# A change to a kernel

A Trainium2 kernel in Tile for eight cores. Each change is traced through the code before it is run; then its result is given, and at the end why.

## The inputs

From the reference program:

~~~python
D_MODEL = 1024
BATCH = 1
SEQ = 1024
DEPTH = 1
DEC_BATCH = 1
DEC_SEQ = 512
PAST_LEN = 128
GRID_W = 64
MIX_W = D_MODEL
HY_W = MIX_W // 2
ATT_W = MIX_W - HY_W
HEAD_DIM = 64
N_HEADS = ATT_W // HEAD_DIM
WIN_ROWS = 8
WIN_COLS = 16
SHORT_CONV = 3
POS_EMB_DIM = 33
POS_BANDS = (POS_EMB_DIM - 1) // 2
FILTER_HIDDEN = 64
FAST_DECAY_PCT = 0.3
SLOW_DECAY_PCT = 1.5
DECAY_TARGET = 1e-2
EPS = 1e-6
N_IN = 4 * HY_W + 4 * ATT_W
kernel_name = "hymba_hyena_natten_encoder"
_drawn_inputs = setup_float32
def setup_float32(seed: int = 0) -> dict:
    key = jax.random.key(0)
    ks = jax.random.split(key, 24)
    f32 = jnp.float32
    nrm = lambda k, shape, s: jax.random.normal(k, shape, f32) * s
    gain = lambda k, shape: 1.0 + 0.01 * jax.random.normal(k, shape, f32)
    return {
        "x_prompt": jax.random.normal(ks[0], (BATCH, SEQ, D_MODEL), f32),
        "x_sample": jax.random.normal(ks[1], (DEC_BATCH, DEC_SEQ, D_MODEL), f32),
        "norm_g": gain(ks[2], (DEPTH, D_MODEL)),
        "w_in": nrm(ks[3], (DEPTH, D_MODEL, N_IN), D_MODEL ** -0.5),
        "conv_w": nrm(ks[4], (DEPTH, SHORT_CONV, 3 * HY_W), SHORT_CONV ** -0.5),
        "conv_b": nrm(ks[5], (DEPTH, 3 * HY_W), 0.01),
        "f_w1": nrm(ks[6], (DEPTH, POS_EMB_DIM, FILTER_HIDDEN), POS_EMB_DIM ** -0.5),
        "f_b1": nrm(ks[7], (DEPTH, FILTER_HIDDEN), 0.1),
        "f_fr1": gain(ks[8], (DEPTH, FILTER_HIDDEN)),
        "f_w2": nrm(ks[9], (DEPTH, FILTER_HIDDEN, FILTER_HIDDEN), FILTER_HIDDEN ** -0.5),
        "f_b2": nrm(ks[10], (DEPTH, FILTER_HIDDEN), 0.1),
        "f_fr2": gain(ks[11], (DEPTH, FILTER_HIDDEN)),
        "f_w3": nrm(ks[12], (DEPTH, FILTER_HIDDEN, 2 * HY_W), FILTER_HIDDEN ** -0.5),
        "hy_bias": nrm(ks[13], (DEPTH, HY_W), 0.5),
        "qn_g": gain(ks[14], (DEPTH, HEAD_DIM)),
        "kn_g": gain(ks[15], (DEPTH, HEAD_DIM)),
        "rpb": nrm(ks[16], (DEPTH, N_HEADS, 2 * WIN_ROWS - 1, 2 * WIN_COLS - 1), 0.02),
        "on_hy": gain(ks[17], (DEPTH, HY_W)),
        "on_att": gain(ks[18], (DEPTH, ATT_W)),
        "w_out": nrm(ks[19], (DEPTH, MIX_W, D_MODEL), MIX_W ** -0.5),
    }
def setup_float32(seed=0):
    import zlib
    import numpy as np
    out = dict(_drawn_inputs(seed))
    spreads = {}
    factors = {'norm_g': 5.363,
     'conv_b': 23.715,
     'f_fr1': 8.0,
     'f_fr2': 8.0,
     'qn_g': 8.0,
     'kn_g': 8.0,
     'rpb': 31.664,
     'on_hy': 64.0,
     'on_att': 64.0}
    for name, (base, spread) in spreads.items():
        noise = np.random.default_rng([zlib.crc32(name.encode()), seed]).standard_normal(out[name].shape)
        drawn = base * np.exp(spread * noise) if base else spread * noise
        out[name] = __import__('jax').numpy.asarray(drawn.astype(out[name].dtype))
    for name, factor in factors.items():
        out[name] = (out[name] * factor).astype(out[name].dtype)
    return out
def setup_inputs():
    return {k: jnp.asarray(v).astype(jnp.bfloat16) for k, v in setup_float32(0).items()}
~~~

## The kernel

This version passes the check below. Parts that the changes do not touch are left out, as marked.

~~~python
import contextlib
import math
import ml_dtypes
import numpy as np
import concourse.bass as bass
from concourse import mybir
from concourse.libnrt import PhysicalAddress, get_dma_mask_from_physical, logical_to_physical_core_id
A = mybir.AluOpType
AF = mybir.ActivationFunctionType
BF, F16, F32, U16 = mybir.dt.bfloat16, mybir.dt.float16, mybir.dt.float32, mybir.dt.uint16
ET = mybir.EngineType
KB = [0, 8, 24, 32]
NEG = -1e30
EPS = 1e-6
MAGIC = 12582912.0
PI2 = 2.0 * math.pi
LNEXP = "natural_log_exp_and_others"
EXPT = "exp_and_others"
DBG = None
def input_shard_spec():
    return {}
def _dft(L):
    i = 2 * np.arange(L, dtype=np.int64) + 1
    ph = (np.outer(i, i) % (8 * L)) * (math.pi / (4 * L))
    return np.ascontiguousarray(np.cos(ph).reshape(L // 128, 128, L).transpose(1, 0, 2)).astype(np.float16)
def _zpos(L):
    t01 = np.linspace(0.0, 1.0, L)
    w = 2.0 * math.pi * np.arange(L) / L
    f = np.linspace(1e-4, 15, 16)
    z = np.concatenate([t01[:, None], np.cos(w[:, None] * f), -np.sin(w[:, None] * f)], 1)
    return np.concatenate([z, z[-1:]], 0)
CO = {}
def _consts():
    c = {}
    parts = []
    def add(nm, arr):
        a = np.ascontiguousarray(arr)
        full = np.zeros((128,) + a.shape[1:], a.dtype)
        full[:a.shape[0]] = a
        b = full.reshape(128, -1).view(np.uint16)
        o = sum(p.shape[1] for p in parts)
        CO[nm] = (o, b.shape[1])
        parts.append(b)
# ... lines 44 to 46 left out
    add("id2", np.tile(np.eye(64, dtype=h), (2, 1)))
# ... lines 48 to 113 left out
def kernel(tc, ins, outs):
    nc = tc.nc
    C = {k: nc.inline_tensor(v, name="k_" + k) for k, v in _consts().items()}
    I = {k: v[0] for k, v in ins.items()}
    pid = nc.sync.partition_id()
    pidg = nc.gpsimd.partition_id()
    dyn = lambda n: bass.ds(pid * n, n)
    V, P, S, T = nc.vector, nc.gpsimd, nc.scalar, nc.tensor
    dma = nc.sync.dma_start
    def dump(name, ap):
        if DBG is not None and name in DBG:
            dma(out=DBG[name][:], in_=ap)
    with tc.sbuf_pool(name="sb", bufs=1) as pool, tc.psum_pool(name="ps", bufs=8) as pp, \
            tc.manual_schedule(engines={ET.PE, ET.Activation}):
        cnt = [0]
        def ps():
            cnt[0] += 1
            return pp.tile([128, 512], F32, name=f"ps{cnt[0]}", tag="ps")
        def sb(name, shape, dt, tag=None):
            return pool.tile(shape, dt, name=name, tag=tag or name)
        gd = P.dma_start
        gdyn = lambda n: bass.ds(pidg * n, n)
        one = lambda ap: ap.unsqueeze(0)
        par = sb("par", [24, 128], BF)
        w2b = sb("w2b", [128, 128], BF)
        rp4 = sb("rp4", [15, 4, 32], BF)
        for t in (par, w2b, rp4):
            V.memset(t[:], 0.0)
        ncst = sum(v[1] for v in CO.values())
        xT = sb("xT", [128, 8, 1536], BF, "xT")
        tsp = nc.sync.dma_start_transpose
        ad = S.dma_start
        xn = sb("xn", [128, 1024], BF)
        xns = sb("xns", [128, 512], BF)
        tsp(out=xT[:, :, 0:512], in_=I["x_prompt"][0:512, :])
        png = sb("png", [8, 128], BF)
        ad(out=png[:], in_=I["norm_g"].rearrange("(k p) -> k p", p=128))
        cst = sb("cst", [128, ncst], U16)
        ad(out=cst[:], in_=C["cst"][:])
        wg = sb("wg", [128, 8, 8, 64], BF, "wg")
        wsrc = I["w_in"].rearrange("(k p) (s m) -> p k s m", p=128, s=8)
        def wload(*ss):
            for s_ in ss:
                dma(out=wg[:, :, s_], in_=wsrc[:, :, s_, dyn(64)])
        wload(4, 5)
        dma(out=rp4[:, 0, 0:31], in_=I["rpb"][bass.ds(pid, 1), :, :].rearrange("a r o -> (a r) o"))
        dma(out=xn[:], in_=I["x_prompt"][dyn(128), :])
        for i in range(2):
            dma(out=xns[64 * i:64 * i + 64, :], in_=I["x_sample"][dyn(64), 512 * i:512 * i + 512])
        zct = sb("zct", [66, 2, 770], F16, "zct")
        dma(out=zct[:], in_=C["zc"][:])
        tsp(out=xT[:, :, 512:1024], in_=I["x_prompt"][512:1024, :])
        wload(6, 7)
        w1s = sb("w1s", [66, 64], BF)
        gd(out=w1s[0:33, :], in_=I["f_w1"][:])
        ad(out=w1s[33:66, :], in_=I["f_w1"][:])
        for i, nme in enumerate(["qn_g", "kn_g", "f_b1", "f_fr1", "f_b2", "f_fr2"]):
            gd(out=par[14 + i:15 + i, 0:64], in_=one(I[nme][:]))
        gd(out=par[0:9, 0:64], in_=I["conv_w"].rearrange("a (g s c) -> (a g) s c", g=3, s=8)[:, bass.ds(pidg, 1), :])
        gd(out=par[9:12, 0:64], in_=I["conv_b"].rearrange("(g s c) -> g s c", g=3, s=8)[:, bass.ds(pidg, 1), :])
        gd(out=par[12:13, 0:64], in_=one(I["on_hy"][gdyn(64)]))
        gd(out=par[13:14, 0:64], in_=one(I["on_att"][gdyn(64)]))
        w3 = sb("w3", [128, 2, 64], BF)
        hyb = sb("hyb", [128, 64], BF)
        wload(1, 2, 0, 3)
        dec = sb("dec", [128, 12, 128], F16, "dec")
        dma(out=dec[:], in_=C["dec"][bass.ds(pid, 1)].rearrange("a p g c -> (a p) g c"))
        w3src = I["f_w3"].rearrange("p (u m) -> p u m", u=2)[:, :, dyn(64)]
        for h in range(2):
            dma(out=w2b[64 * h:64 * h + 64, 64 * h:64 * h + 64], in_=I["f_w2"][:])
            dma(out=w3[64 * h:64 * h + 64], in_=w3src)
        dma(out=hyb[:], in_=I["hy_bias"][dyn(64)].partition_broadcast(128))
        m1 = sb("m1", [128, 8, 1024], F16)
        m5 = sb("m5", [128, 4, 512], F16)
        wo = sb("wo", [128, 8, 1024], BF)
        def cc_(nm, dt=F16):
            o, n = CO[nm]
            return cst[:, o:o + n].bitcast(dt)
        ident, jj, bo = cc_("id"), cc_("jj"), cc_("bo")
        id2 = cc_("id2")
        b2, ww = cc_("b2"), cc_("ww")
        cms, cmt, crs, crt = (cc_(n, BF) for n in ("ms", "mt", "rs", "rt"))
        cs = cc_("cs", F32).rearrange("p (g f) -> p g f", f=2)
        idb = sb("idb", [128, 128], BF)
        P.tensor_copy(out=idb[:], in_=ident)
        onesb = sb("onesb", [128, 128], BF)
        V.memset(onesb[:], 1.0)
# ... lines 201 to 209 left out
        V.memset(epst2[:], 0.0)
        prm = sb("prm", [128, 40], F32)
        pt = ps()
        T.matmul(pt[:, 32:40], lhsT=png[:], rhs=ident[0:8, 0:8], start=True, stop=True)
        V.tensor_copy(out=prm[:, 32:40], in_=pt[:, 32:40])
        def sin_layer(pa, pb, fr, frb, out):
            a = sb("fa_" + str(cnt[0]), [128, 770], F32, "fa")
            V.tensor_scalar(out=a[:, 0:512], in0=pa[:, 0:512], scalar1=fr, scalar2=frb, op0=A.mult, op1=A.add)
            V.tensor_scalar(out=a[:, 512:770], in0=pb[:, 0:258], scalar1=fr, scalar2=frb, op0=A.mult, op1=A.add)
            r = sb("fb_" + str(cnt[0]), [128, 770], F32, "fb")
            V.tensor_scalar(out=r[:], in0=a[:], scalar1=MAGIC, scalar2=-MAGIC, op0=A.add, op1=A.add)
            V.tensor_tensor(out=a[:], in0=a[:], in1=r[:], op=A.subtract)
            S.activation(out[:], a[:], AF.Sin, scale=6.283185)
        w16 = sb("w16", [128, 8, 512], F16, "w16")
        def wscale(eng, s0):
            o = w16[:, :, 64 * s0:64 * s0 + 128].rearrange("p k (s m) -> p k s m", s=2)
            if eng is S:
                for k in range(8):
                    S.activation(o[:, k], wg[:, k, s0:s0 + 2], AF.Copy, scale=prm[:, 32 + k:33 + k])
            else:
                eng.tensor_tensor(out=w16[:, :, 64 * s0:64 * s0 + 128], in0=wg[:, :, s0:s0 + 2].rearrange("p k s m -> p k (s m)"),
                                  in1=prm[:, 32:40].unsqueeze(2).to_broadcast([128, 8, 128]), op=A.mult)
        rst = sb("rst", [128, 8, 192], F16)
        rsth = sb("rsth", [128, 768], F16)
        rch = [rst[:, 0:4, 0:128], rst[:, 4:8, 0:128], rst[:, :, 128:192]]
        def by_tok(ap, ch):
            return ap.rearrange("p (r t) -> p r t", t=64 if ch == 2 else 128)
        def token_rstd():
            jk = sb("xjk", [128, 1024], BF, "kt")
            sq = sb("ssx", [128, 2], F32)
            wscale(V, 4)
            S.activation(jk[:], xn[:], AF.Square, accum_out=sq[:, 0:1])
            S.activation(jk[:, 0:512], xns[:], AF.Square, accum_out=sq[:, 1:2])
            dg = sb("dg", [128, 192], F32)
            V.tensor_scalar(out=dg[:, 0:128], in0=ident, scalar1=sq[:, 0:1], scalar2=None, op0=A.mult)
            V.tensor_scalar(out=dg[:, 128:192], in0=id2, scalar1=sq[:, 1:2], scalar2=None, op0=A.mult)
            p = ps()
            pz = zfull(4, 0, range(4))
            T.matmul(p[:, 0:192], lhsT=onesf[:], rhs=dg[:], start=True, stop=True)
            S.activation(dg[:], p[:, 0:192], AF.Ln, scale=1.0 / 1024, bias=epst[:])
            mine = sb("rmine", [128, 192], F16)
            S.activation(mine[:], dg[:], AF.Exp, scale=-0.5)
            with tc.collective(replica_groups=[list(range(8))], shared_outs=[rst[:]], sems=1) as cc:
                inc = cc.remote_dma_broadcast_einops(rst[:], mine[:], remote_sem=cc.sems[0], repeat="R p f -> S p R f")
                cc.wait_inc(cc.sems[0], inc, acquire=[rst[:]])
            tsp(out=xT[:, :, 1024:1536], in_=I["x_sample"][:, :])
            dma(out=m1[:], in_=C["m1"][:])
            dma(out=m5[:], in_=C["m5"][:])
            for i in range(2):
                dma(out=wo[64 * i:64 * i + 64], in_=I["w_out"][512 * i:512 * i + 512, :].rearrange("(r p) d -> p r d", p=64))
            rv = [rsth[:, 0:512].rearrange("p (r t) -> p r t", t=128), rsth[:, 512:768].rearrange("p (r t) -> p r t", t=64)]
            for i, (lo, hi) in enumerate(((0, 128), (128, 192))):
                for h in range(2):
                    P.tensor_copy(out=rv[i][64 * h:64 * h + 64], in_=rst[64 * h:64 * h + 64, 4 * h:4 * h + 4, lo:hi])
            return pz
        zv = sb("zv", [128, 1536], F16)
        qa, ka = sb("qa", [65, 4, 12, 16, 2], F16), sb("ka", [65, 4, 6, 32, 4], F16)
        vb = sb("vb", [64, 4, 6, 32, 4], F16)
        def zfull(s0, ch, ks=range(8), p=None):
            p = p or ps()
            for k in ks:
                T.matmul(p[:], lhsT=w16[:, k, 64 * s0:64 * s0 + 128], rhs=xT[:, k, 512 * ch:512 * ch + 512], start=(k == 0), stop=(k == 7))
            return p
        def z_evac(ch, p):
            z = sb(f"zqk{ch}", [128, 512], F16, f"zqk{ch % 2}")
            V.tensor_tensor(out=by_tok(z[:], ch), in0=by_tok(p[:], ch), in1=rch[ch], op=A.mult)
            return z
        def qk_sq(ch, z):
            sq = sb(f"sqk{ch}", [128, 512], F16, f"sqk{ch % 2}")
            S.activation(sq[:], z[:], AF.Square)
            return sq
        def v_blocks(ch):
            blocks(vb, zv[0:64, 512 * ch:512 * ch + 512], ch, S)
        def blocks(dst, src, ch, eng):
            for b in range(4):
                (S.copy if eng is S else eng.tensor_copy)(out=dst[0:64, b, 2 * ch:2 * ch + 2].rearrange("p t c r -> p t r c"),
                                in_=src.rearrange("p (t r c) -> p t r c", t=2, r=4)[:, :, :, KB[b]:KB[b] + 32])
        def qk_norm_mm(sq):
            p = ps()
            T.matmul(p[:], lhsT=bo, rhs=sq[:], start=True, stop=True)
            return p
        def qk_fin(ch, z, p):
            l = sb(f"lqk{ch}", [128, 512], F32, "ln")
            S.activation(l[:], p[:], AF.Ln, scale=1.0 / 64, bias=epst[:])
            r = sb(f"rqk{ch}", [128, 512], F16, "rqk")
            S.activation(r[:], l[:], AF.Exp, scale=-0.5)
            V.scalar_tensor_tensor(out=z[:], in0=z[:], scalar=gqk, in1=r[:], op0=A.mult, op1=A.mult)
            for b in range(4):
                S.copy(out=qa[0:64, b, 4 * ch:4 * ch + 4].rearrange("p m c r -> p m r c"),
                       in_=z[0:64, :].rearrange("p (m r c) -> p m r c", m=4, r=2)[:, :, :, 16 * b:16 * b + 16])
            blocks(ka, z[64:128, :], ch, V)
        def v_evac(ch, p):
            c = slice(512 * ch, 512 * ch + 512)
            V.tensor_tensor(out=by_tok(zv[:, c], ch), in0=by_tok(p[:], ch), in1=rch[ch], op=A.mult)
        zg = sb("zg", [128, 768], F16)
        def zhalf(s, base, n):
            p = ps()
            for k in range(8):
                for h in range(2):
                    T.matmul(p[64 * h:64 * h + 64, 0:n], lhsT=w16[:, k, 64 * s:64 * s + 64],
                             rhs=xT[:, k, base + h * n:base + h * n + n], start=(k == 0), stop=(k == 7))
            return p
        class Hy:
            def __init__(self, nm, base, n, r0):
                self.nm, self.base, self.n, self.r0 = nm, base, n, r0
                self.zp = sb("zp" + nm, [128, 3, n + 2], F16, "zp" + nm)
                V.memset(self.zp[0:64, :, 0:1], 0.0)
                V.memset(self.zp[64:128, :, n + 1:n + 2], 0.0)
                self.cv = sb("cv" + nm, [128, 3, n], F16)
            def gen(self, g):
                n, zp, cv = self.n, self.zp, self.cv
                rs = rsth[:, self.r0:self.r0 + n]
                p = zhalf(g, self.base, n)
                if g == 3:
                    V.tensor_tensor(out=zg[:, self.r0:self.r0 + n], in0=p[:, 0:n], in1=rs, op=A.mult)
                    return
                V.tensor_tensor(out=zp[:, g, 1:n + 1], in0=p[:, 0:n], in1=rs, op=A.mult)
                V.tensor_copy(out=zp[0:64, g, n + 1:n + 2], in_=zp[64:128, g, 1:2])
                V.tensor_copy(out=zp[64:128, g, 0:1], in_=zp[0:64, g, n:n + 1])
                P.tensor_scalar(out=cv[:, g], in0=zp[:, g, 1:n + 1], scalar1=cw(1, g), scalar2=cb(g), op0=A.mult, op1=A.add)
                t0 = sb(f"t0{self.nm}{g}", [128, n], F16, "ct0")
                t2 = sb(f"t2{self.nm}{g}", [128, n], F16, "ct2")
                V.tensor_scalar(out=t2[:], in0=zp[:, g, 2:n + 2], scalar1=cw(2, g), scalar2=None, op0=A.mult)
                S.activation(t0[:], zp[:, g, 0:n], AF.Copy, scale=cw(0, g))
                (V if self.nm == "s" else P).tensor_tensor(out=cv[:, g], in0=cv[:, g], in1=t0[:], op=A.add)
                V.tensor_tensor(out=cv[:, g], in0=cv[:, g], in1=t2[:], op=A.add)
            def utr(self):
                n, nm = self.n, self.nm
                u = sb("u" + nm, [128, n], BF)
                V.tensor_tensor(out=u[:], in0=self.cv[:, 1], in1=self.cv[:, 2], op=A.mult)
                nt = n // 128
                p = ps()
                pv = p[:].bitcast(BF)[:, 0:n].rearrange("p (j h c) -> p j h c", j=nt, h=2)
                for j in range(nt):
                    T.transpose(pv[:, j].rearrange("p h c -> p (h c)"), u[:, 128 * j:128 * j + 128], idb[:])
                uT = sb("uT" + nm, [128, 2 * nt, 64], BF)
                S.copy(out=uT[:].rearrange("p (h j) c -> p h j c", h=2), in_=pv.rearrange("p j h c -> p h j c"))
                self.uT = uT
            def urev(self):
                n, nm = self.n, self.nm
                nt = n // 64
                p = ps()
                T.matmul(p[:, 0:n], lhsT=jj, rhs=self.uT[:].rearrange("p j c -> p (j c)"), start=True, stop=True)
                ur = sb("ur" + nm, [128, nt, 64], BF)
                V.tensor_copy(out=ur[:], in_=p[:, 0:n].rearrange("p (j c) -> p j c", c=64)[:, ::-1, :])
                self.uR = ur
        def kspec(nm, g0, nt, M, L):
            kk = sb("kk" + nm, [128, 2, nt, 64], F16, "kk")
            for i, src in enumerate((hp[:, g0:g0 + nt], hmr[nm][:])):
                p = ps()
                for fb in range(nt):
                    for tt in range(nt):
                        T.matmul(p[:, 64 * fb:64 * fb + 64], lhsT=M[:, tt, 128 * fb:128 * fb + 128], rhs=src[:, tt, :],
                                 start=(tt == 0), stop=(tt == nt - 1))
                S.copy(out=kk[:, i], in_=p[:, 0:64 * nt].rearrange("p (f c) -> p f c", f=nt))
            cc = cs[:, g0:g0 + nt, 0:1].to_broadcast([128, nt, 64])
            ss = cs[:, g0:g0 + nt, 1:2].to_broadcast([128, nt, 64])
            t = sb("kt" + nm, [128, 2, nt, 64], BF, "kt")
            kr, ks = sb("kr" + nm, [128, nt, 64], BF), sb("ks" + nm, [128, nt, 64], BF)
            hb = sb("hb" + nm, [128, 64], F32)
            S.activation(hb[:], hyb[:], AF.Copy, scale=1.0 / L)
            P.tensor_tensor(out=t[:, 0], in0=kk[:, 0], in1=cc, op=A.mult)
            P.tensor_tensor(out=t[:, 1], in0=kk[:, 1], in1=ss, op=A.mult)
            P.tensor_tensor(out=t[:, 0], in0=t[:, 0], in1=hb[:].unsqueeze(1).to_broadcast([128, nt, 64]), op=A.add)
            P.tensor_tensor(out=kr[:], in0=t[:, 0], in1=t[:, 1], op=A.add)
            P.tensor_tensor(out=t[:, 0], in0=kk[:, 1], in1=cc, op=A.mult)
            P.tensor_tensor(out=t[:, 1], in0=kk[:, 0], in1=ss, op=A.mult)
            P.tensor_tensor(out=ks[:], in0=t[:, 0], in1=t[:, 1], op=A.subtract)
            return kr, ks
        def fwd(nm, nt, M, hy, kr, ks):
            U = sb("U" + nm, [128, 2, nt, 64], BF, "U")
# ... lines 381 to 391 left out
            Y = sb("Y" + nm, [128, 2, nt, 64], BF, "Y")
# ... lines 393 to 396 left out
        def inv(nt, M, Y):
            n = nt * 64
            L = 2 * n
            p = ps()
            for i in range(2):
                for fb in range(nt):
                    for h in range(2):
                        rhs = M[:, fb, n * h:n * h + n] if i == 0 else (M[:, fb, L - 1 - n * h:L - 1 - n * h - n:-1] if h == 0 else M[:, fb, n - 1::-1])
                        T.matmul(p[64 * h:64 * h + 64, 0:n], lhsT=Y[:, i, fb, :], rhs=rhs,
                                 start=(i == 0 and fb == 0), stop=(i == 1 and fb == nt - 1))
            return p
# ... lines 408 to 410 left out
        class Att:
            def __init__(self, nm, row0, rows, tiles):
                self.nm, self.row0, self.rows, self.tiles = nm, row0, rows, tiles
                self.np, self.nT = rows // 2, rows // 4
                self.m0, self.T0 = row0 // 2, row0 // 4
                self.mx = sb("mx" + nm, [128, self.np], F32)
                self.jk = sb("jk" + nm, [128, 384], BF, "jk")
                self.va = sb("va" + nm, [128, 4 * self.nT, 128], F16)
                P.memset(self.va[:, :, 0:64], 1.0)
            def smax(self, ms):
                for m in ms:
                    inter = self.rows == 16 and 2 <= m <= 5
                    t0, t1 = (0, 2) if m < 2 or self.rows == 8 else ((0, 3) if m < 4 else ((1, 4) if m < 6 else (2, 4)))
                    n = 4 * (t1 - t0)
                    p = ps()
                    for b in range(4):
                        for kr in range(4):
                            pass
                        o = p[32 * b:32 * b + 32, 0:32 * n].rearrange("p (c t r) -> p t c r", c=32, r=4)
                        T.matmul(o, lhsT=qa[0:64, b, self.m0 + m].rearrange("p c r -> p (c r)"),
                                 rhs=ka[0:64, b, self.T0 + t0:self.T0 + t1], start=True, stop=True, tile_position=(0, 32 * b))
                    d0 = 4 * t0 - 2 * m + 7
                    V.tensor_tensor_reduce(out=self.jk[:, 0:32 * n].rearrange("p (c s) -> p c s", c=32), in0=p[:, 0:32 * n].rearrange("p (c s) -> p c s", c=32),
                                           in1=(bSi if inter else bS)[:, :, d0:d0 + n], scale=1.0, scalar=-3e38, op0=A.add, op1=A.max, accum_out=self.mx[:, m:m + 1])
            def vtr(self):
                p = ps()
                pv = p[:].bitcast(F16)[:, 0:4 * self.nT * 64].rearrange("p (t c) -> p t c", c=64)
                for t in range(self.nT):
                    for b in range(4):
                        T.transpose(pv[:, 4 * t + b, :], vb[:, b, self.T0 + t].rearrange("p c r -> p (c r)"), ident[0:64, 0:64])
                S.copy(out=self.va[:, :, 64:128], in_=pv)
            def rowmax(self):
                mn = sb("mn" + self.nm, [128, self.np], F16)
                V.tensor_scalar(out=mn[:], in0=self.mx[:], scalar1=-1.0, scalar2=None, op0=A.mult)
                idq = ident.rearrange("p (b x) -> p b x", b=4)
                for m0 in range(0, self.np, 4):
                    p = ps()
                    pr = p[0:1, :].rearrange("p (b m x) -> p b m x", b=4, m=4)
                    for m in range(m0, m0 + 4):
                        T.matmul(pr[:, :, m - m0, :], lhsT=mn[:, m:m + 1], rhs=idq, start=True, stop=True)
                    S.copy(out=qa[64:65, :, self.m0 + m0:self.m0 + m0 + 4].rearrange("p b m c r -> p b (m c r)"),
                           in_=p[0:1, :].rearrange("p (b x) -> p b x", b=4))
            def probs(self):
# ... lines 454 to 467 left out
                for grp in groups:
                    p = ps()
                    o = 0
                    for b, gi in grp:
                        for Ti, off, ra, rb, segs in base[gi]:
# ... lines 473 to 475 left out
                            for sa, se, intr in segs:
                                D = (sa - 4 * Ti + 4) // 2
# ... lines 478 to 516 left out
        def gate(dst, src, sc):
            S.activation(dst, src, AF.Tanh, scale=0.5)
            P.tensor_scalar(out=dst, in0=dst, scalar1=sc, scalar2=sc, op0=A.mult, op1=A.add)
            V.tensor_tensor(out=dst, in0=dst, in1=src, op=A.mult)
        grp8 = [list(range(8))]
        class Tail:
            def __init__(self, nm, n, c0, tok0, tk):
                self.nm, self.n, self.c0, self.tok0, self.tk = nm, n, c0, tok0, tk
                self.snd = sb("snd" + nm, [128, 8, tk + 4], BF, {"p": "dec", "s": None}[nm])
                self.rcv = sb("rcv" + nm, [128, 8, tk + 4], BF, {"p": "hd", "s": None}[nm])
                V.memset(self.snd[:, :, tk:tk + 4], 0.0)
            def hy(self, pY, cv):
                n, nm, tk, c0, snd = self.n, self.nm, self.tk, self.c0, self.snd
                yh = sb("yh" + nm, [128, n], BF)
                V.tensor_tensor(out=yh[:], in0=pY[:, 0:n], in1=cv[:, 0], op=A.mult)
                for h in range(2):
                    V.tensor_tensor(out=snd[0:64, 4 * h:4 * h + 4, 0:tk], in0=yh[64 * h:64 * h + 64, :].rearrange("p (s t) -> p s t", t=tk),
                                    in1=sgh[64 * h:64 * h + 64, c0:c0 + n].rearrange("p (s t) -> p s t", t=tk), op=A.mult)
                self.sqh = sb("sqh" + nm, [128, n], BF)
                P.tensor_tensor(out=self.sqh[:], in0=yh[:], in1=yh[:], op=A.mult)
            def att(self):
                tk, tok0, L, snd = self.tk, self.tok0, 2 * self.n, self.snd
                self.sqa = sb("sqa" + self.nm, [128, L], BF)
                V.tensor_tensor(out=self.sqa[64:128, :], in0=ya[64:128, tok0:tok0 + L], in1=ya[64:128, tok0:tok0 + L], op=A.mult)
                V.tensor_tensor(out=snd[64:128, :, 0:tk], in0=ya[64:128, tok0:tok0 + L].rearrange("p (s t) -> p s t", t=tk),
                                in1=sgv[64:128, tok0:tok0 + L].rearrange("p (s t) -> p s t", t=tk), op=A.mult)
# ... lines 543 to 554 left out
            def a2a(self, cc, rv):
                inc = cc.remote_dma_broadcast_einops(self.rcv[:], self.snd[:], remote_sem=rv, rearrange="R p S f -> S p R f")
                cc.wait_inc(rv, inc, acquire=[self.rcv[:]])
            def rs(self):
                tk = self.tk
                self.ss = ss = sb("ss" + self.nm, [128, 2], F32)
                V.tensor_reduce(out=ss[0:tk], in_=self.rcv[0:tk, :, tk:tk + 4].rearrange("p r (l f) -> p f r l", l=2), axis=mybir.AxisListType.XY, op=A.add)
                if tk == 64:
                    V.tensor_copy(out=ss[64:128], in_=ss[0:64])
                S.activation(ss[:], ss[:], AF.Ln, scale=1.0 / 512, bias=epst[:])
                S.activation(ss[:], ss[:], AF.Exp, scale=-0.5)
            def proj_p(self):
                self.res = sb("resp", [128, 1024], BF, "zct")
                tmp = sb("tmpp", [128, 1024], F32, "w16")
                rcv, ss = self.rcv, self.ss
                for hf in range(2):
                    c = slice(512 * hf, 512 * hf + 512)
                    ph, pa_ = ps(), ps()
                    for r in range(8):
                        T.matmul(ph[:], lhsT=rcv[0:64, r, 0:128], rhs=wo[0:64, r, c], start=(r == 0), stop=(r == 7))
                        T.matmul(pa_[:], lhsT=rcv[64:128, r, 0:128], rhs=wo[64:128, r, c], start=(r == 0), stop=(r == 7))
                    V.scalar_tensor_tensor(out=tmp[:, c], in0=ph[:], scalar=ss[:, 0:1], in1=xn[:, c], op0=A.mult, op1=A.add)
                    V.scalar_tensor_tensor(out=self.res[:, c], in0=pa_[:], scalar=ss[:, 1:2], in1=tmp[:, c], op0=A.mult, op1=A.add)
            def proj_s(self):
                self.res = sb("ress", [128, 512], BF)
                tmp = sb("tmps", [128, 512], F32, "h1")
                rcv, ss = self.rcv, self.ss
                ph, pa_ = ps(), ps()
                for r in range(8):
                    for hf in range(2):
# ... lines 585 to 590 left out
            def gather(self, cc, rv, al):
                for arm in tc.SwitchCoreId([ET.Pool], n=512):
                    rank = arm.logical % 8
                    first = arm.logical - rank
                    phys = [logical_to_physical_core_id(first + r, arm.node_id_4, trn_type="TRN2") for r in range(8)]
                    masks = [get_dma_mask_from_physical(p, phys[0]) for p in phys]
                    to = PhysicalAddress.from_phys(phys[0], node_id=arm.node_id_4)
                    cc.remote_dma(al[:, rank], self.res[:], remote_sem=rv, pid=to.pnc, routing_id=to.rid,
                                  dma_engine_mask=masks[rank])
                    if rank == 0:
                        cc.wait_inc(rv, sum(bin(m).count("1") for m in masks), acquire=[al])
        S.preload_act_table_set(LNEXP)
        rgn = contextlib.ExitStack()
        rgn.enter_context(tc.manual_schedule(engines={ET.DVE}))
        pz40 = token_rstd()
        zfull(4, 0, range(4, 8), pz40)
        pa, pb = ps(), ps()
        for h in range(2):
            T.matmul(pa[64 * h:64 * h + 64, 0:512], lhsT=w1s[:], rhs=zct[:, h, 0:512], start=True, stop=True)
            T.matmul(pb[64 * h:64 * h + 64, 0:258], lhsT=w1s[:], rhs=zct[:, h, 512:770], start=True, stop=True)
        P.tensor_copy(out=par[0:24, 64:128], in_=par[0:24, 0:64])
        pt2 = ps()
        T.matmul(pt2[:, 0:24], lhsT=par[:], rhs=ident[0:24, 0:24], start=True, stop=True)
        S.copy(out=prm[:, 0:24], in_=pt2[:, 0:24])
        S.activation(epst2[:], epst2[:], AF.Sin)
        cw = lambda a, g: prm[:, 3 * a + g:3 * a + g + 1]
        cb = lambda g: prm[:, 9 + g:10 + g]
        px = sb("px", [128, 12], F32)
        V.tensor_scalar(out=px[:, 1:2], in0=prm[:, 17:18], scalar1=1.0 / PI2, scalar2=None, op0=A.mult)
        V.tensor_scalar(out=px[:, 3:4], in0=prm[:, 19:20], scalar1=1.0 / PI2, scalar2=None, op0=A.mult)
        V.tensor_tensor(out=px[:, 2:3], in0=px[:, 1:2], in1=prm[:, 16:17], op=A.mult)
        V.tensor_tensor(out=px[:, 4:5], in0=px[:, 3:4], in1=prm[:, 18:19], op=A.mult)
        V.tensor_scalar(out=px[0:64, 0:1], in0=prm[0:64, 14:15], scalar1=0.125, scalar2=None, op0=A.mult)
        V.tensor_copy(out=px[64:128, 0:1], in_=prm[64:128, 15:16])
        V.tensor_scalar(out=px[:, 5:7], in0=prm[:, 12:14], scalar1=0.5, scalar2=None, op0=A.mult)
        gqk = px[:, 0:1]
        V.tensor_copy(out=rp4[:, 1:4], in_=rp4[:, 0:1].to_broadcast([15, 3, 32]))
        rpp = ps()
        T.matmul(rpp[:, 0:15], lhsT=rp4[:].rearrange("p a b -> p (a b)"), rhs=ident[0:15, 0:15], start=True, stop=True)
        rS, rT = sb("rS", [64, 16], BF), sb("rT", [128, 12], BF)
        V.memset(rS[:], 0.0)
        for q in range(2):
            V.tensor_copy(out=rS[32 * q:32 * q + 32, q:min(16, q + 15)], in_=rpp[32 * q:32 * q + 32, 0:15])
        for k in range(4):
            V.tensor_copy(out=rT[32 * k:32 * k + 32, :], in_=rpp[32 * k:32 * k + 32, k:k + 12])
        h1 = sb("h1", [128, 770], F16, "h1")
        sin_layer(pa, pb, px[:, 1:2], px[:, 2:3], h1)
        pz41 = zfull(4, 1)
        pS, pT_ = ps(), ps()
        for kc in range(32):
            for b in range(4):
                y0 = 31 - kc - (KB[b] - 16 * b)
                T.matmul(pS[32 * b:32 * b + 32, 16 * kc:16 * kc + 16], lhsT=b2[0:64, 2 * y0:2 * y0 + 32], rhs=rS[:], start=True, stop=True,
                         tile_position=(0, 32 * b))
        wscale(V, 6)
        for e in range(32):
            T.matmul(pT_[:, 12 * e:12 * e + 12], lhsT=ww[:, 4 * (31 - e):4 * (31 - e) + 128], rhs=rT[:, ::-1], start=True, stop=True)
        pa, pb = ps(), ps()
        for pz, c0, n in ((pa, 0, 512), (pb, 512, 258)):
            T.matmul(pz[:, 0:n], lhsT=w2b[:], rhs=h1[:, c0:c0 + n], start=True, stop=True)
        h2 = sb("h2", [128, 770], F16, "h2")
        sin_layer(pa, pb, px[:, 3:4], px[:, 4:5], h2)
        pz60 = zfull(6, 0)
        S.preload_act_table_set(LNEXP)
        bS, bSi = sb("bS", [128, 32, 16], BF), sb("bSi", [128, 32, 16], BF)
        V.tensor_tensor(out=bS[:], in0=pS[:].rearrange("p (k d) -> p k d", k=32), in1=cms.unsqueeze(2).to_broadcast([128, 32, 16]), op=A.add)
        P.tensor_tensor(out=bSi[:], in0=bS[:], in1=crs.unsqueeze(1).to_broadcast([128, 32, 16]), op=A.add)
        pz61 = zfull(6, 1)
        z0 = z_evac(0, pz40)
        z1 = z_evac(1, pz41)
        bT, bTi = sb("bT", [128, 4, 6, 16, 2], BF), sb("bTi", [128, 4, 6, 16, 2], BF)
        tv = pT_[:, 0:384].rearrange("p (e d q) -> p d e q", e=32, q=2)
        for b in range(4):
            e0 = 16 * b - KB[b]
            V.tensor_tensor(out=bT[:, b], in0=tv[:, :, e0:e0 + 16, :],
                            in1=cmt[:, 16 * b:16 * b + 16].unsqueeze(1).unsqueeze(3).to_broadcast([128, 6, 16, 2]), op=A.add)
            P.tensor_tensor(out=bTi[:, b], in0=bT[:, b], in1=crt.rearrange("p (d q) -> p d q", q=2).unsqueeze(2).to_broadcast([128, 6, 16, 2]), op=A.add)
        P.memset(ka[64:65], 1.0)
        rgn.close()
        q0 = qk_sq(0, z0)
        q1 = qk_sq(1, z1)
        n0 = qk_norm_mm(q0)
        n1 = qk_norm_mm(q1)
        qk_fin(0, z0, n0)
        qk_fin(1, z1, n1)
        wscale(V, 0)
        wscale(P, 2)
        HP = Hy("p", 0, 512, 0)
        HS = Hy("s", 1024, 256, 512)
        AP_ = Att("p", 0, 16, [[(0, 8, [(0, 4, False), (4, 8, True)]), (0, 12, [(0, 4, False), (4, 12, True)])],
                               [(4, 16, [(4, 12, True), (12, 16, False)]), (8, 16, [(8, 12, True), (12, 16, False)])]])
        AS = Att("s", 16, 8, [[(0, 8, [(0, 8, False)]), (0, 8, [(0, 8, False)])]])
        HP.gen(1)
        HP.gen(2)
        hd = sb("hd", [128, 12, 128], F16, "hd")
        for g0, ng in ((0, 4), (4, 4), (8, 2), (10, 2)):
            p = ps()
            for i in range(ng):
                g = g0 + i
                h = g // 4 if g < 8 else (g - 8) // 2
                c0 = (g % 4) * 128 if g < 8 else 513 + (g % 2) * 128
                hs = slice(64 * h, 64 * h + 64)
                for uu in range(2):
                    T.matmul(p[:, 128 * i + 64 * uu:128 * i + 64 * uu + 64], lhsT=h2[hs, c0 + uu:c0 + uu + 128],
                             rhs=w3[hs, uu, :], start=True, stop=True)
            V.tensor_tensor(out=hd[:, g0:g0 + ng], in0=p[:, 0:128 * ng].rearrange("p (g c) -> p g c", g=ng), in1=dec[:, g0:g0 + ng], op=A.mult)
        hp, hm = sb("hp", [128, 12, 64], F16, "h1h"), sb("hm", [128, 12, 64], F16, "h1l")
        V.tensor_tensor(out=hm[:], in0=hd[:, :, 0:64], in1=hd[:, :, 64:128], op=A.subtract)
        P.tensor_tensor(out=hp[:], in0=hd[:, :, 0:64], in1=hd[:, :, 64:128], op=A.add)
        v_evac(0, pz60)
        v_evac(1, pz61)
        HP.gen(0)
        hmr = {}
        for nm, g0, nt in (("p", 0, 8), ("s", 8, 4)):
            p = ps()
            T.matmul(p[:, 0:64 * nt], lhsT=jj, rhs=hm[:, g0:g0 + nt].rearrange("p g c -> p (g c)"), start=True, stop=True)
            hmr[nm] = sb("hmr" + nm, [128, nt, 64], F16)
            S.copy(out=hmr[nm][:], in_=p[:, 0:64 * nt].rearrange("p (g c) -> p g c", c=64)[:, ::-1, :])
        v_blocks(0)
        v_blocks(1)
        krP, ksP = kspec("p", 0, 8, m1, 1024)
        AP_.smax(range(0, 4))
        AP_.vtr()
        HP.utr()
        HP.gen(3)
        AP_.smax(range(4, 8))
        HP.urev()
        TP = Tail("p", 512, 0, 0, 128)
        TS = Tail("s", 256, 512, 1024, 64)
        p = zfull(6, 2)
        v_evac(2, p)
        AP_.rowmax()
        AP_.probs()
        YP = fwd("p", 8, m1, HP, krP, ksP)
        AP_.pv()
        AP_.fin()
        HS.gen(3)
        S.preload_act_table_set(EXPT)
        for ch in range(2):
            gate(sgv[64:128, 512 * ch:512 * ch + 512], zv[64:128, 512 * ch:512 * ch + 512], px[64:128, 6:7])
        gate(sgh[:, 0:512], zg[:, 0:512], px[:, 5:6])
        TP.att()
        pYP = inv(8, m1, YP)
        TP.hy(pYP, HP.cv)
        gate(sgv[64:128, 1024:1536], zv[64:128, 1024:1536], px[64:128, 6:7])
        gate(sgh[:, 512:768], zg[:, 512:768], px[:, 5:6])
        S.preload_act_table_set(LNEXP)
        p = zfull(4, 2)
        z2 = z_evac(2, p)
        TP.ssq()
        q2 = qk_sq(2, z2)
        HS.gen(1)
        HS.gen(2)
        alp = sb("alp", [128, 8, 1024], BF, "m1")
        als = sb("als", [128, 8, 512], BF, "wg")
        cst_ = contextlib.ExitStack()
        cc = cst_.enter_context(tc.collective(replica_groups=grp8, shared_outs=[TP.rcv[:], TS.rcv[:], alp[:], als[:]], sems=4))
        sem = cc.sems
        TP.a2a(cc, sem[0])
        HS.gen(0)
        n2 = qk_norm_mm(q2)
        qk_fin(2, z2, n2)
        HS.utr()
        krS, ksS = kspec("s", 8, 4, m5, 512)
        HS.urev()
        AS.smax(range(4))
        v_blocks(2)
        AS.vtr()
# ... lines 759 to 761 left out
        for i in tc.Switch({ET.SP: pid}, 8):
            if i == 0:
                dma(out=outs[0][0].rearrange("(r p) d -> p r d", p=128), in_=alp[:])
        AS.rowmax()
        YS = fwd("s", 4, m5, HS, krS, ksS)
# ... lines 767 to 770 left out
        pYS = inv(4, m5, YS)
        TS.hy(pYS, HS.cv)
        TS.ssq()
        TS.a2a(cc, sem[2])
# ... lines 775 to 777 left out
        for i in tc.Switch({ET.SP: pid}, 8):
            for hf in range(2 if i == 0 else 0):
                dma(out=outs[1][0].rearrange("(r p) d -> p r d", p=64)[:, :, 512 * hf:512 * hf + 512], in_=als[64 * hf:64 * hf + 64])
        cst_.close()
~~~

## The check

Each version is built for the chip and then run in the instruction-level simulator with its race detector on. The run must end, and the outputs must be finite and agree with the reference within bounds. A version can fail by a data race, a semaphore race, a deadlock, NaN or inf, wrong values, a read of memory that it has not written, or a refusal by the build. The simulator fills memory that was never written with NaN and refuses most reads of bytes that still belong to an earlier tile. Tile gives a tile its slot at its first write; tiles of one tag take their slots in the order in which the code first writes them, while other ready work may be reordered; a deadlock over slots is found when the kernel is built.

## Change 1, to the kernel above

~~~diff
--- before.py
+++ after.py
@@ -167,6 +167,8 @@
         w1s = sb("w1s", [66, 64], BF)
         gd(out=w1s[0:33, :], in_=I["f_w1"][:])
         ad(out=w1s[33:66, :], in_=I["f_w1"][:])
+        for h in range(2):
+            ad(out=w2b[64 * h:64 * h + 64, 64 * h:64 * h + 64], in_=I["f_w2"][:])
         for i, nme in enumerate(["qn_g", "kn_g", "f_b1", "f_fr1", "f_b2", "f_fr2"]):
             gd(out=par[14 + i:15 + i, 0:64], in_=one(I[nme][:]))
         gd(out=par[0:9, 0:64], in_=I["conv_w"].rearrange("a (g s c) -> (a g) s c", g=3, s=8)[:, bass.ds(pidg, 1), :])
@@ -176,13 +178,12 @@
         w3 = sb("w3", [128, 2, 64], BF)
         hyb = sb("hyb", [128, 64], BF)
         wload(1, 2, 0, 3)
+        w3src = I["f_w3"].rearrange("p (u m) -> p u m", u=2)[:, :, dyn(64)]
+        for h in range(2):
+            dma(out=w3[64 * h:64 * h + 64], in_=w3src)
+        dma(out=hyb[:], in_=I["hy_bias"][dyn(64)].partition_broadcast(128))
         dec = sb("dec", [128, 12, 128], F16, "dec")
         dma(out=dec[:], in_=C["dec"][bass.ds(pid, 1)].rearrange("a p g c -> (a p) g c"))
-        w3src = I["f_w3"].rearrange("p (u m) -> p u m", u=2)[:, :, dyn(64)]
-        for h in range(2):
-            dma(out=w2b[64 * h:64 * h + 64, 64 * h:64 * h + 64], in_=I["f_w2"][:])
-            dma(out=w3[64 * h:64 * h + 64], in_=w3src)
-        dma(out=hyb[:], in_=I["hy_bias"][dyn(64)].partition_broadcast(128))
         m1 = sb("m1", [128, 8, 1024], F16)
         m5 = sb("m5", [128, 4, 512], F16)
         wo = sb("wo", [128, 8, 1024], BF)
@@ -221,14 +222,14 @@
             V.tensor_tensor(out=a[:], in0=a[:], in1=r[:], op=A.subtract)
             S.activation(out[:], a[:], AF.Sin, scale=6.283185)
         w16 = sb("w16", [128, 8, 512], F16, "w16")
-        def wscale(eng, s0):
-            o = w16[:, :, 64 * s0:64 * s0 + 128].rearrange("p k (s m) -> p k s m", s=2)
+        def wscale(eng, s0, n):
             if eng is S:
                 for k in range(8):
-                    S.activation(o[:, k], wg[:, k, s0:s0 + 2], AF.Copy, scale=prm[:, 32 + k:33 + k])
+                    S.activation(w16[:, k, 64 * s0:64 * (s0 + n)], wg[:, k, s0:s0 + n].rearrange("p s m -> p (s m)"), AF.Copy,
+                                 scale=prm[:, 32 + k:33 + k])
             else:
-                eng.tensor_tensor(out=w16[:, :, 64 * s0:64 * s0 + 128], in0=wg[:, :, s0:s0 + 2].rearrange("p k s m -> p k (s m)"),
-                                  in1=prm[:, 32:40].unsqueeze(2).to_broadcast([128, 8, 128]), op=A.mult)
+                eng.tensor_tensor(out=w16[:, :, 64 * s0:64 * (s0 + n)], in0=wg[:, :, s0:s0 + n].rearrange("p k s m -> p k (s m)"),
+                                  in1=prm[:, 32:40].unsqueeze(2).to_broadcast([128, 8, 64 * n]), op=A.mult)
         rst = sb("rst", [128, 8, 192], F16)
         rsth = sb("rsth", [128, 768], F16)
         rch = [rst[:, 0:4, 0:128], rst[:, 4:8, 0:128], rst[:, :, 128:192]]
@@ -237,7 +238,7 @@
         def token_rstd():
             jk = sb("xjk", [128, 1024], BF, "kt")
             sq = sb("ssx", [128, 2], F32)
-            wscale(V, 4)
+            wscale(V, 4, 2)
             S.activation(jk[:], xn[:], AF.Square, accum_out=sq[:, 0:1])
             S.activation(jk[:, 0:512], xns[:], AF.Square, accum_out=sq[:, 1:2])
             dg = sb("dg", [128, 192], F32)
@@ -249,6 +250,7 @@
             S.activation(dg[:], p[:, 0:192], AF.Ln, scale=1.0 / 1024, bias=epst[:])
             mine = sb("rmine", [128, 192], F16)
             S.activation(mine[:], dg[:], AF.Exp, scale=-0.5)
+            wscale(P, 6, 2)
             with tc.collective(replica_groups=[list(range(8))], shared_outs=[rst[:]], sems=1) as cc:
                 inc = cc.remote_dma_broadcast_einops(rst[:], mine[:], remote_sem=cc.sems[0], repeat="R p f -> S p R f")
                 cc.wait_inc(cc.sems[0], inc, acquire=[rst[:]])
@@ -288,15 +290,19 @@
             p = ps()
             T.matmul(p[:], lhsT=bo, rhs=sq[:], start=True, stop=True)
             return p
-        def qk_fin(ch, z, p):
+        def qk_act(ch, p):
             l = sb(f"lqk{ch}", [128, 512], F32, "ln")
             S.activation(l[:], p[:], AF.Ln, scale=1.0 / 64, bias=epst[:])
-            r = sb(f"rqk{ch}", [128, 512], F16, "rqk")
+            r = sb(f"rqk{ch}", [128, 512], F16, f"rqk{ch % 2}")
             S.activation(r[:], l[:], AF.Exp, scale=-0.5)
+            return r
+        def qk_mul(z, r):
             V.scalar_tensor_tensor(out=z[:], in0=z[:], scalar=gqk, in1=r[:], op0=A.mult, op1=A.mult)
+        def q_blocks(ch, z):
             for b in range(4):
                 S.copy(out=qa[0:64, b, 4 * ch:4 * ch + 4].rearrange("p m c r -> p m r c"),
                        in_=z[0:64, :].rearrange("p (m r c) -> p m r c", m=4, r=2)[:, :, :, 16 * b:16 * b + 16])
+        def k_blocks(ch, z):
             blocks(ka, z[64:128, :], ch, V)
         def v_evac(ch, p):
             c = slice(512 * ch, 512 * ch + 512)
@@ -317,6 +323,10 @@
                 V.memset(self.zp[64:128, :, n + 1:n + 2], 0.0)
                 self.cv = sb("cv" + nm, [128, 3, n], F16)
             def gen(self, g):
+                self.gen_a(g)
+                if g < 3:
+                    self.gen_b(g)
+            def gen_a(self, g):
                 n, zp, cv = self.n, self.zp, self.cv
                 rs = rsth[:, self.r0:self.r0 + n]
                 p = zhalf(g, self.base, n)
@@ -328,10 +338,14 @@
                 V.tensor_copy(out=zp[64:128, g, 0:1], in_=zp[0:64, g, n:n + 1])
                 P.tensor_scalar(out=cv[:, g], in0=zp[:, g, 1:n + 1], scalar1=cw(1, g), scalar2=cb(g), op0=A.mult, op1=A.add)
                 t0 = sb(f"t0{self.nm}{g}", [128, n], F16, "ct0")
-                t2 = sb(f"t2{self.nm}{g}", [128, n], F16, "ct2")
+                t2 = sb(f"t2{self.nm}{g}", [128, n], F16, f"ct2{g}")
                 V.tensor_scalar(out=t2[:], in0=zp[:, g, 2:n + 2], scalar1=cw(2, g), scalar2=None, op0=A.mult)
                 S.activation(t0[:], zp[:, g, 0:n], AF.Copy, scale=cw(0, g))
                 (V if self.nm == "s" else P).tensor_tensor(out=cv[:, g], in0=cv[:, g], in1=t0[:], op=A.add)
+                self.t2 = getattr(self, "t2", {})
+                self.t2[g] = t2
+            def gen_b(self, g):
+                cv, t2 = self.cv, self.t2[g]
                 V.tensor_tensor(out=cv[:, g], in0=cv[:, g], in1=t2[:], op=A.add)
             def utr(self):
                 n, nm = self.n, self.nm
@@ -603,16 +617,25 @@
         rgn = contextlib.ExitStack()
         rgn.enter_context(tc.manual_schedule(engines={ET.DVE}))
         pz40 = token_rstd()
+        V.tensor_copy(out=rp4[:, 1:4], in_=rp4[:, 0:1].to_broadcast([15, 3, 32]))
+        rS, rT = sb("rS", [64, 16], BF), sb("rT", [128, 12], BF)
+        V.memset(rS[:], 0.0)
         zfull(4, 0, range(4, 8), pz40)
-        pa, pb = ps(), ps()
-        for h in range(2):
-            T.matmul(pa[64 * h:64 * h + 64, 0:512], lhsT=w1s[:], rhs=zct[:, h, 0:512], start=True, stop=True)
-            T.matmul(pb[64 * h:64 * h + 64, 0:258], lhsT=w1s[:], rhs=zct[:, h, 512:770], start=True, stop=True)
+        rpp = ps()
+        T.matmul(rpp[:, 0:15], lhsT=rp4[:].rearrange("p a b -> p (a b)"), rhs=ident[0:15, 0:15], start=True, stop=True)
         P.tensor_copy(out=par[0:24, 64:128], in_=par[0:24, 0:64])
         pt2 = ps()
         T.matmul(pt2[:, 0:24], lhsT=par[:], rhs=ident[0:24, 0:24], start=True, stop=True)
         S.copy(out=prm[:, 0:24], in_=pt2[:, 0:24])
         S.activation(epst2[:], epst2[:], AF.Sin)
+        pa, pb = ps(), ps()
+        for h in range(2):
+            T.matmul(pa[64 * h:64 * h + 64, 0:512], lhsT=w1s[:], rhs=zct[:, h, 0:512], start=True, stop=True)
+            T.matmul(pb[64 * h:64 * h + 64, 0:258], lhsT=w1s[:], rhs=zct[:, h, 512:770], start=True, stop=True)
+        for q in range(2):
+            V.tensor_copy(out=rS[32 * q:32 * q + 32, q:min(16, q + 15)], in_=rpp[32 * q:32 * q + 32, 0:15])
+        for k in range(4):
+            V.tensor_copy(out=rT[32 * k:32 * k + 32, :], in_=rpp[32 * k:32 * k + 32, k:k + 12])
         cw = lambda a, g: prm[:, 3 * a + g:3 * a + g + 1]
         cb = lambda g: prm[:, 9 + g:10 + g]
         px = sb("px", [128, 12], F32)
@@ -624,15 +647,6 @@
         V.tensor_copy(out=px[64:128, 0:1], in_=prm[64:128, 15:16])
         V.tensor_scalar(out=px[:, 5:7], in0=prm[:, 12:14], scalar1=0.5, scalar2=None, op0=A.mult)
         gqk = px[:, 0:1]
-        V.tensor_copy(out=rp4[:, 1:4], in_=rp4[:, 0:1].to_broadcast([15, 3, 32]))
-        rpp = ps()
-        T.matmul(rpp[:, 0:15], lhsT=rp4[:].rearrange("p a b -> p (a b)"), rhs=ident[0:15, 0:15], start=True, stop=True)
-        rS, rT = sb("rS", [64, 16], BF), sb("rT", [128, 12], BF)
-        V.memset(rS[:], 0.0)
-        for q in range(2):
-            V.tensor_copy(out=rS[32 * q:32 * q + 32, q:min(16, q + 15)], in_=rpp[32 * q:32 * q + 32, 0:15])
-        for k in range(4):
-            V.tensor_copy(out=rT[32 * k:32 * k + 32, :], in_=rpp[32 * k:32 * k + 32, k:k + 12])
         h1 = sb("h1", [128, 770], F16, "h1")
         sin_layer(pa, pb, px[:, 1:2], px[:, 2:3], h1)
         pz41 = zfull(4, 1)
@@ -642,46 +656,51 @@
                 y0 = 31 - kc - (KB[b] - 16 * b)
                 T.matmul(pS[32 * b:32 * b + 32, 16 * kc:16 * kc + 16], lhsT=b2[0:64, 2 * y0:2 * y0 + 32], rhs=rS[:], start=True, stop=True,
                          tile_position=(0, 32 * b))
-        wscale(V, 6)
         for e in range(32):
             T.matmul(pT_[:, 12 * e:12 * e + 12], lhsT=ww[:, 4 * (31 - e):4 * (31 - e) + 128], rhs=rT[:, ::-1], start=True, stop=True)
+        bS, bSi = sb("bS", [128, 32, 16], BF), sb("bSi", [128, 32, 16], BF)
+        bT, bTi = sb("bT", [128, 4, 6, 16, 2], BF), sb("bTi", [128, 4, 6, 16, 2], BF)
+        sS, sT = sb("sS", [128, 512], BF, "zps"), sb("sT", [128, 384], BF, "ct20")
+        S.copy(out=sS[:], in_=pS[:])
+        S.copy(out=sT[:], in_=pT_[:, 0:384])
+        wscale(P, 1, 2)
+        P.tensor_tensor(out=bS[:], in0=sS[:].rearrange("p (k d) -> p k d", k=32), in1=cms.unsqueeze(2).to_broadcast([128, 32, 16]), op=A.add)
+        P.tensor_tensor(out=bSi[:], in0=bS[:], in1=crs.unsqueeze(1).to_broadcast([128, 32, 16]), op=A.add)
+        tv = sT[:].rearrange("p (e d q) -> p d e q", e=32, q=2)
+        for b in range(4):
+            e0 = 16 * b - KB[b]
+            P.tensor_tensor(out=bT[:, b], in0=tv[:, :, e0:e0 + 16, :],
+                            in1=cmt[:, 16 * b:16 * b + 16].unsqueeze(1).unsqueeze(3).to_broadcast([128, 6, 16, 2]), op=A.add)
+            P.tensor_tensor(out=bTi[:, b], in0=bT[:, b], in1=crt.rearrange("p (d q) -> p d q", q=2).unsqueeze(2).to_broadcast([128, 6, 16, 2]), op=A.add)
         pa, pb = ps(), ps()
         for pz, c0, n in ((pa, 0, 512), (pb, 512, 258)):
             T.matmul(pz[:, 0:n], lhsT=w2b[:], rhs=h1[:, c0:c0 + n], start=True, stop=True)
+        wscale(S, 0, 1)
         h2 = sb("h2", [128, 770], F16, "h2")
         sin_layer(pa, pb, px[:, 3:4], px[:, 4:5], h2)
+        S.preload_act_table_set(LNEXP)
         pz60 = zfull(6, 0)
-        S.preload_act_table_set(LNEXP)
-        bS, bSi = sb("bS", [128, 32, 16], BF), sb("bSi", [128, 32, 16], BF)
-        V.tensor_tensor(out=bS[:], in0=pS[:].rearrange("p (k d) -> p k d", k=32), in1=cms.unsqueeze(2).to_broadcast([128, 32, 16]), op=A.add)
-        P.tensor_tensor(out=bSi[:], in0=bS[:], in1=crs.unsqueeze(1).to_broadcast([128, 32, 16]), op=A.add)
         pz61 = zfull(6, 1)
         z0 = z_evac(0, pz40)
+        q0 = qk_sq(0, z0)
         z1 = z_evac(1, pz41)
-        bT, bTi = sb("bT", [128, 4, 6, 16, 2], BF), sb("bTi", [128, 4, 6, 16, 2], BF)
-        tv = pT_[:, 0:384].rearrange("p (e d q) -> p d e q", e=32, q=2)
-        for b in range(4):
-            e0 = 16 * b - KB[b]
-            V.tensor_tensor(out=bT[:, b], in0=tv[:, :, e0:e0 + 16, :],
-                            in1=cmt[:, 16 * b:16 * b + 16].unsqueeze(1).unsqueeze(3).to_broadcast([128, 6, 16, 2]), op=A.add)
-            P.tensor_tensor(out=bTi[:, b], in0=bT[:, b], in1=crt.rearrange("p (d q) -> p d q", q=2).unsqueeze(2).to_broadcast([128, 6, 16, 2]), op=A.add)
+        q1 = qk_sq(1, z1)
         P.memset(ka[64:65], 1.0)
-        rgn.close()
-        q0 = qk_sq(0, z0)
-        q1 = qk_sq(1, z1)
         n0 = qk_norm_mm(q0)
         n1 = qk_norm_mm(q1)
-        qk_fin(0, z0, n0)
-        qk_fin(1, z1, n1)
-        wscale(V, 0)
-        wscale(P, 2)
+        k0 = qk_act(0, n0)
+        k1 = qk_act(1, n1)
         HP = Hy("p", 0, 512, 0)
-        HS = Hy("s", 1024, 256, 512)
         AP_ = Att("p", 0, 16, [[(0, 8, [(0, 4, False), (4, 8, True)]), (0, 12, [(0, 4, False), (4, 12, True)])],
                                [(4, 16, [(4, 12, True), (12, 16, False)]), (8, 16, [(8, 12, True), (12, 16, False)])]])
         AS = Att("s", 16, 8, [[(0, 8, [(0, 8, False)]), (0, 8, [(0, 8, False)])]])
-        HP.gen(1)
-        HP.gen(2)
+        v_evac(0, pz60)
+        qk_mul(z0, k0)
+        q_blocks(0, z0)
+        HP.gen_a(1)
+        k_blocks(0, z0)
+        qk_mul(z1, k1)
+        q_blocks(1, z1)
         hd = sb("hd", [128, 12, 128], F16, "hd")
         for g0, ng in ((0, 4), (4, 4), (8, 2), (10, 2)):
             p = ps()
@@ -695,11 +714,15 @@
                              rhs=w3[hs, uu, :], start=True, stop=True)
             V.tensor_tensor(out=hd[:, g0:g0 + ng], in0=p[:, 0:128 * ng].rearrange("p (g c) -> p g c", g=ng), in1=dec[:, g0:g0 + ng], op=A.mult)
         hp, hm = sb("hp", [128, 12, 64], F16, "h1h"), sb("hm", [128, 12, 64], F16, "h1l")
+        HP.gen_a(2)
         V.tensor_tensor(out=hm[:], in0=hd[:, :, 0:64], in1=hd[:, :, 64:128], op=A.subtract)
         P.tensor_tensor(out=hp[:], in0=hd[:, :, 0:64], in1=hd[:, :, 64:128], op=A.add)
-        v_evac(0, pz60)
+        k_blocks(1, z1)
+        HP.gen_b(1)
         v_evac(1, pz61)
-        HP.gen(0)
+        HP.gen_a(0)
+        HP.gen_b(2)
+        wscale(P, 3, 1)
         hmr = {}
         for nm, g0, nt in (("p", 0, 8), ("s", 8, 4)):
             p = ps()
@@ -708,6 +731,9 @@
             S.copy(out=hmr[nm][:], in_=p[:, 0:64 * nt].rearrange("p (g c) -> p g c", c=64)[:, ::-1, :])
         v_blocks(0)
         v_blocks(1)
+        rgn.close()
+        HP.gen_b(0)
+        HS = Hy("s", 1024, 256, 512)
         krP, ksP = kspec("p", 0, 8, m1, 1024)
         AP_.smax(range(0, 4))
         AP_.vtr()
@@ -749,7 +775,10 @@
         TP.a2a(cc, sem[0])
         HS.gen(0)
         n2 = qk_norm_mm(q2)
-        qk_fin(2, z2, n2)
+        r2 = qk_act(2, n2)
+        qk_mul(z2, r2)
+        q_blocks(2, z2)
+        k_blocks(2, z2)
         HS.utr()
         krS, ksS = kspec("s", 8, 4, m5, 512)
         HS.urev()
~~~

### Trace

**Step 1. The hunks.**
- Loads: `w2b`'s two DMAs go to the ACT queue. `w3` and `hyb` load before `dec`.
- `wscale` takes a section count `n`. `wscale(V, 4, 2)` keeps its place and `wscale(P, 6, 2)` precedes the first collective.
- `qk_fin` splits into `qk_act`, `qk_mul`, `q_blocks`, `k_blocks`. Tag `rqk` becomes `rqk0`/`rqk1`.
- `gen` splits into `gen_a` and `gen_b`. Tag `ct2` becomes `ct20`, `ct21`, `ct22`, with `t2` kept in a dict.
- The `rp4` copy, `rpp`, `rS` and `rT` move up, and the `w1s` matmuls move after `pt2`.
- `pS` and `pT_` are copied by ACT to `sS` (tag `zps`) and `sT` (tag `ct20`). Pool forms `bS`, `bSi`, `bT`, `bTi`. `wscale(P, 1, 2)` and `wscale(S, 0, 1)` are added.
- The DVE manual region now ends after `v_blocks(1)`. The `HP` and `hd` work up to `HP.gen_b(2)` lies inside it, reordered, and `HS` is built after it. `wscale(P, 3, 1)` follows `HP.gen_b(2)`.
- Channel 2 calls the four pieces in turn.

**Step 2. Coverage of `w16`.** Is any section read before it is scaled? The calls cover 4-5, 6-7, 1-2, 0 and 3, so 0 to 7 once each. `zfull(6, 0)` reads columns 384:512, written by `wscale(P, 6, 2)`, which is earlier. `gen_a(1)` and `gen_a(2)` read sections 1 and 2, `gen_a(0)` section 0, and `HP.gen(3)` section 3; each write is earlier in the trace. For n=1 the Pool form is `w16[:, :, 192:256]` against `to_broadcast([128, 8, 64])`, equal shapes. In the ACT form, k=0, 3 and 7 write `w16[:, k, 0:64]` from a [128, 64] view with a [128,1] fp32 scale, `prm[:, 32+k]`, written by `V.tensor_copy(out=prm[:, 32:40]...)`. The Trainium skill's ScalarE page says copy is filler in every table set, so running it between two Sin calls selects a valid entry.

**Step 3. PSUM slots.** PE, ACT and DVE follow trace order here, so more than 8 live `ps` tiles at a first write could deadlock. The live count runs:
- `pz40` 1; `p` 2, back to 1 after Ln.
- `rpp` 2, `pt2` 3, back to 2 after the `prm` copy.
- `pa`, `pb` 4; the `rT` copies end `rpp`: 3; `sin_layer` ends `pa`, `pb`: 1.
- `pz41` 2, `pS` and `pT_` 4; the ACT copies bring 2.
- second `pa`, `pb` 4, then 2; `pz60`, `pz61` 4; the two `z_evac` calls bring 2.
- `n0`, `n1` 4; the Ln calls bring 2; `v_evac(0, pz60)` 1.
- `zhalf(1)` 2 then 1; each `hd` bank 2 then 1; `zhalf(2)` likewise; `v_evac(1)` 0.

The peak is 4 of 8. No slot cycle arises, and later code begins with no more banks held than before.

**Step 4. Shared SBUF tags.** Could a borrowed slot be taken from a live tile?
- `zps`: `sS` (1024 bytes) is first written by `S.copy(out=sS[:], in_=pS[:])` and last read by Pool's `bS` add. `HS.zp` (3·258·2 = 1548 bytes) is first written by its `V.memset`, now after `rgn.close()`. Code order is `sS`, then `zp`, with no reader of `sS` after that. Had `HS` stayed in its old place the order would still have held.
- `ct20`: `sT` (768 bytes) is last read by the `bT` add for b=3. The next tile is `t2` of `HP.gen_a(0)`, later in the trace; then `HS.gen(0)`'s.
- `ct21` and `ct22`: `HP`'s tiles end at `gen_b(1)` and `gen_b(2)`, both before `HS.gen(1)`.
- `rqk0`: `k0` ends at `qk_mul(z0, k0)`, long before `r2`. `ln`: the Exp of channel 0 reads it before the Ln of channel 1 writes.
- `ct0`: `t0` is read inside its own `gen_a` by Pool's add.

Every new tile's first write is later in the trace than its predecessor's last reader, so these waits all point backward.

**Step 5. The wider DVE order.** Does a DVE instruction wait on something that is later in the trace? `rp4`'s copy needs the memset and the SP DMA. The `rS` copies need `rpp`, whose matmul needs that copy, placed before it. `gen_a(1)` needs `rsth`, written by Pool inside `token_rstd`. `qk_mul(z0, k0)` needs ACT's Exp in `qk_act`. `gen_a(0)`'s `t2` needs `sT`'s Pool readers, which need ACT copies issued earlier. `k_blocks(1, z1)` needs only `qk_mul(z1, k1)`. All sources are earlier; Pool is not fixed in order and has no forward need either.

**Step 6. Operands on Pool and ACT.** The PSUM page says GpSimd can never touch PSUM. The old `bT` add read `pT_`, so moving it directly would be refused; the new one reads `tv = sT[:].rearrange(...)`, and `sT` comes from `pool`, SBUF. Shapes: 384 = 32·6·2, so `tv` is [128, 6, 32, 2]; for b=0 `e0`=0, b=1 `e0`=8, b=3 `e0`=16, each slice of 16 inside 32. `bT[:, b]` is [128, 6, 16, 2], and `cmt`'s broadcast matches. `pS` is covered: kc=0 to 31 write 16 columns each, four partition groups. `pT_` columns 0:384 are written by 32 times 12. The copies therefore read nothing unwritten.

**Step 7. Values.** Does the bf16 copy lose bias precision? `rS` and `rT` are bf16, and `bS` and `bT` were bf16 already, so the copy adds at most one more bf16 rounding, and none where the left-out `b2` and `ww` are selections. `_consts` is partly left out and is not guessed at. A mask add after this rounding remains finite.

**Step 8. Conv and attention pieces.** `cv[:, g]` receives Pool's centre term, then `t0`, then `t2` in `gen_b`; the three accesses overlap, so Tile orders them. `HP.utr` reads `cv` 1 and 2 after `gen_b(1)` and `gen_b(2)`; `TP.hy` reads `cv` 0 after `gen_b(0)`. For g=3 `gen_a` returns early and `gen` skips `gen_b`, so no missing key. `z0` is squared before `qk_mul` overwrites it, and `q_blocks` and `k_blocks` read it after. `z2` on `zqk0` is far later. `ka` and `qa` receive the same slices as before.

**Step 9. DMAs and the collective.** `w2b` is zeroed by `V.memset` in the first loop, and the two ACT DMAs then fill its diagonal blocks, before `T.matmul(... lhsT=w2b[:] ...)`. `pid`-indexed loads remain on SP. The semaphore waits, `sems`, and `acquire` lists are unchanged; `wscale(P, 6, 2)` touches only `w16`, `wg` and `prm`, none of them shared outputs. The transposes keep their single SP stream.

**Step 10. Space.** Growth is two 1 KiB `ct2` slots and one 1 KiB `rqk` slot, 3 KiB; `cst` is partly unseen, so no total is formed.

**Step 11. Forecast.** No fault was met. The riskiest new access is Pool's read of `sT` while `ct20` waits for `t2`; it is closed by `HP.gen_a(0)` coming after all four `bT` adds. The remaining doubt is the unseen lines. The version is expected to pass.

Verdict before the run: it passes the check (chance of passing: 87 in 100).

### Result

The version passed the check.

## Why change 1 passed

A near version deadlocked:

~~~text
concourse.bass_interp.DeadlockException: Deadlock detected!
Tile alp_1355 (needed by I-1357, InstRemoteDMABroadcastHostgenTriggerAnt from kernel.py::773) is waiting for a slot of tag 'm1' of pool 'sb' (bufs=1); all of that tag's slots are held by m1_158.
Tile t2p0_663 (needed by I-664, InstTensorScalarPtr from kernel.py::342) is waiting for a slot of tag 'ct20' of pool 'sb' (bufs=1); all of that tag's slots are held by t2p2_629.
If the tiles on a line above must be live at the same time, raise bufs= for their tag or give some of them another tag.
[cut]
~~~

From that version to this one:

~~~diff
--- before.py
+++ after.py
@@ -339,5 +339,5 @@
                 P.tensor_scalar(out=cv[:, g], in0=zp[:, g, 1:n + 1], scalar1=cw(1, g), scalar2=cb(g), op0=A.mult, op1=A.add)
                 t0 = sb(f"t0{self.nm}{g}", [128, n], F16, "ct0")
-                t2 = sb(f"t2{self.nm}{g}", [128, n], F16, f"ct2{g % 2}")
+                t2 = sb(f"t2{self.nm}{g}", [128, n], F16, f"ct2{g}")
                 V.tensor_scalar(out=t2[:], in0=zp[:, g, 2:n + 2], scalar1=cw(2, g), scalar2=None, op0=A.mult)
                 S.activation(t0[:], zp[:, g, 0:n], AF.Copy, scale=cw(0, g))
~~~

The place most easily broken is the split of `gen`. Formerly `t2` was written and consumed inside one call, so the single tag `ct2` sufficed. Now `HP.gen_a(2)` writes its `t2`, and the only reader is the add in `HP.gen_b(2)`, which is written after `HP.gen_a(0)`. Both stand before `rgn.close()`, so DVE keeps code order: the write of the g=0 `t2` is issued before the read of the g=2 one. With `bufs=1` the two tiles need different tags.

`f"ct2{g}"` gives `ct20`, `ct21`, `ct22`. In `ct20` the g=0 tile follows only `sT`, whose last reader, Pool's `bT` add for b=3, comes earlier. `ct22` holds only the g=2 tile of `HP` until `HS.gen(2)`.

The near version's `f"ct2{g % 2}"` put g=2 and g=0 both on `ct20`. Its message names the pair: `t2p0_663`, needed by I-664 (InstTensorScalarPtr), waits for a slot held by `t2p2_629`. That slot is released by an add queued behind I-664 on DVE, a cycle. The `alp_1355` line, waiting for `m1_158`, is likely a consequence, since the last printed readers of `m1`, the matmuls of `inv(8, m1, YP)`, lie behind the stall. The one-slot rule comes from the message and the check; the DVE order comes from the code.

On a chip. No chip run of this version is shown, and a pass in the simulator leaves that open.

The trace in hindsight. Step 4 decided it: its check that every first write comes after "its predecessor's last reader" covers `ct20`, `ct21` and `ct22`. It did not say that `HP.gen_a(0)` stands between `HP.gen_a(2)` and `HP.gen_b(2)`, the interleaving that keeps g=2 and g=0 from sharing one slot; step 11 ranked the `sT` hand-over instead. No step's conclusion is false here, but step 4's "by Pool's add" holds for `HP` only: `(V if self.nm == "s" else P)` puts that read of `t0` on DVE for `HS`, still inside its own `gen_a`. The counts hold on recounting: a PSUM peak of 4 of 8, 1548 bytes for `HS.zp`, and 3 KiB of growth. The result settles the space total left open in step 10 and the extra rounding of step 7, as far as the check's bounds go. Steps 7 and 10 leaned on the left-out lines of `_consts`.

To carry over. When a function is split so that a temporary is written in one half and read in the other, and calls are interleaved on an engine with fixed order, list which temporaries are live together and check that each has its own slot under the tag expression.
